# A change to a kernel

A Trainium2 kernel in raw Bass. Each change is traced through the code before it is run; then its result is given, and at the end why.

## The inputs

From the reference program:

~~~python
D_MODEL = 1024
BATCH = 1
SEQ = 1024
DEPTH = 1
D_MIX = 1024
HEAD_DIM = 64
BLOCK = 128
A_HEADS = 8
A_KV_HEADS = 2
A_REP = A_HEADS // A_KV_HEADS
A_WIDTH = A_HEADS * HEAD_DIM
WINDOW = 128
B_HEADS = 8
B_NOPE = 64
B_ROPE = 32
B_V = 64
B_WIDTH = B_HEADS * B_V
Q_LORA = 384
KV_LORA = 256
ROPE_BASE = 10000.0
EPS = 1e-6
IN_SIZES = (
    A_WIDTH,
    A_KV_HEADS * HEAD_DIM,
    A_KV_HEADS * HEAD_DIM,
    A_WIDTH,
    Q_LORA,
    KV_LORA,
    B_ROPE,
    B_WIDTH,
)
IN_COLS = int(sum(IN_SIZES))
kernel_name = "hymba_swa_sink_alibi_mla_encoder"
_drawn_inputs = setup_inputs
def setup_inputs(seed: int = 0) -> dict:
    key = jax.random.key(seed)
    ks = jax.random.split(key, 12)
    f32 = jnp.float32
    x = jax.random.normal(ks[0], (BATCH, SEQ, D_MODEL), f32)
    norm_mix = 1.0 + 0.01 * jax.random.normal(ks[1], (DEPTH, D_MODEL), f32)
    w_in = jax.random.normal(ks[2], (DEPTH, D_MODEL, IN_COLS), f32) * D_MODEL ** -0.5
    attn_sink = 0.5 * jax.random.normal(ks[3], (DEPTH, A_HEADS), f32)
    q_a_norm = 1.0 + 0.01 * jax.random.normal(ks[4], (DEPTH, Q_LORA), f32)
    w_uq = jax.random.normal(ks[5], (DEPTH, Q_LORA, B_HEADS * (B_NOPE + B_ROPE)), f32) * Q_LORA ** -0.5
    kv_a_norm = 1.0 + 0.01 * jax.random.normal(ks[6], (DEPTH, KV_LORA), f32)
    w_ukv = jax.random.normal(ks[7], (DEPTH, KV_LORA, B_HEADS * (B_NOPE + B_V)), f32) * KV_LORA ** -0.5
    w_out = jax.random.normal(ks[8], (DEPTH, D_MIX, D_MODEL), f32) * D_MIX ** -0.5
    final_norm = 1.0 + 0.01 * jax.random.normal(ks[9], (D_MODEL,), f32)
    return {"x": x, "norm_mix": norm_mix, "w_in": w_in, "attn_sink": attn_sink,
            "q_a_norm": q_a_norm, "w_uq": w_uq, "kv_a_norm": kv_a_norm, "w_ukv": w_ukv,
            "w_out": w_out, "final_norm": final_norm}
def setup_inputs(seed=0):
    import zlib
    import numpy as np
    out = dict(_drawn_inputs(seed))
    spreads = {}
    factors = {'norm_mix': 8.0, 'attn_sink': 8.0, 'q_a_norm': 8.0, 'kv_a_norm': 8.0, 'final_norm': 5.694}
    for name, (base, spread) in spreads.items():
        noise = np.random.default_rng([zlib.crc32(name.encode()), seed]).standard_normal(out[name].shape)
        drawn = base * np.exp(spread * noise) if base else spread * noise
        out[name] = __import__('jax').numpy.asarray(drawn.astype(out[name].dtype))
    for name, factor in factors.items():
        out[name] = (out[name] * factor).astype(out[name].dtype)
    return out
~~~

## The kernel

This version passes the check below. Parts that the changes do not touch are left out, as marked.

~~~python
from contextlib import ExitStack
import numpy as np
import concourse.bass as bass
from concourse import mybir
F32 = mybir.dt.float32
F32R = mybir.dt.float32r
ALU = mybir.AluOpType
ACT = mybir.ActivationFunctionType
AX = mybir.AxisListType
P = 128
SEQ = 1024
D = 1024
NT = SEQ // P
KT = D // P
HALF = 512
# ... lines 16 to 19 left out
ROPE = 32
HR = ROPE // 2
QK = HD + ROPE
QL = 384
KVL = 256
QLT = QL // P
KVLT = KVL // P
LT = QLT + KVLT
A_SCALE = HD ** -0.5
B_SCALE = QK ** -0.5
EPS = 1e-6
MASKED = 1e30
QA, KA, VA, GA, CQ = 0, 512, 640, 768, 1280
# ... lines 33 to 40 stand in the diff
def f(ap):
    return ap.bitcast(F32)
def encoder(nc, x, norm_mix, w_in, attn_sink, q_a_norm, w_uq, kv_a_norm, w_ukv, w_out, final_norm,
            rope_nat, rope_q, dist, out):
    q_scr = nc.dram_tensor("q_nope_scratch", [HEADS * HD, SEQ], F32, kind="Internal").ap()
    qr_scr = nc.dram_tensor("q_rope_scratch", [2, P, SEQ], F32, kind="Internal").ap()
    k_scr = nc.dram_tensor("k_nope_scratch", [HEADS * HD, SEQ], F32, kind="Internal").ap()
    kr_scr = nc.dram_tensor("k_rope_scratch", [ROPE, SEQ], F32, kind="Internal").ap()
    v_scr = nc.dram_tensor("v_scratch", [SEQ, HEADS * HD], F32, kind="Internal").ap()
    with ExitStack() as ctx:
        def sem(name):
            return ctx.enter_context(nc.semaphore(name))
        def at(name, kb, shape, dt=F32):
            return nc.alloc_sbuf_tensor_at(name, shape, dt, offset=BASE + int(kb * 1024))
        ident = at("ident", 0, [P, P])
        stat = at("stat", 0.5, [P, 96])
        sinkb = at("sinkb", 0.875, [P, HEADS])
        nsink = at("nsink", 0.90625, [P, HEADS])
        hT_hi = at("hT_hi", 1, [P, KT, SEQ], F32R)
        hT_lo = at("hT_lo", 33, [P, KT, SEQ], F32R)
        wn_hi = at("wn_hi", 65, [P, KT, NW], F32R)
        wn_lo = at("wn_lo", 90, [P, KT, NW], F32R)
        wn_raw = at("wn_raw", 115, [P, 3, NW])
        x_in = at("x_in", 124.5, [P, 2, D])
# ... lines 65 to 70 stand in the diff
        kr_t = at("kr_t", 154, [P, 4, NT, HR])
        r_nat = at("r_nat", 156, [P, 2, NT, HR])
        vA = at("vA", 157, [P, NT, GROUPS, P], F32R)
        latT_hi = at("latT_hi", 165, [P, LT, SEQ], F32R)
        latT_lo = at("latT_lo", 185, [P, LT, SEQ], F32R)
        uq_raw = at("uq_raw", 115, [P, QLT, HEADS, QK])
# ... lines 77 to 83 left out
        stage = at("stage", 89, [P, 4, HALF])
        r_tmp = at("r_tmp", 97, [P, 4, HALF])
# ... lines 86 to 90 left out
        w_raw = at("w_raw", 115, [P, 2, KT, P])
        w_hi = at("w_hi", 124.5, [P, 2, KT, P], F32R)
        w_lo = at("w_lo", 132.5, [P, 2, KT, P], F32R)
        distb = at("distb", 140.5, [P, 3 * P])
        p_w = at("p_w", 142, [P, 2, REP, 3 * P])
        ol_w = at("ol_w", 154, [HD, HALF])
        pT_wh = at("pT_wh", 197, [P, 2, HALF], F32R)
        pT_wl = at("pT_wl", 201, [P, 2, HALF], F32R)
        Y = at("Y", 165, [P, KT, SEQ])
        pT_hi = at("pT_hi", 1, [P, 2, NT, HALF], F32R)
        pT_lo = at("pT_lo", 33, [P, 2, NT, HALF], F32R)
# ... lines 102 to 106 left out
        ol_b = at("ol_b", 113, [HD, HALF])
# ... lines 108 to 111 left out
        wo_raw = at("wo_raw", 148.5, [P, 4, D])
        o_b = at("o_b", 197, [P, 2, HALF])
        OUT_KB = {"y_hi": (65, 73, 81, 5, 69, 37, 21, 53), "y_lo": (97, 101, 124.5, 9, 77, 41, 25, 57),
                  "wo_hi": (115, 105, 89, 13, 85, 45, 29, 61), "wo_lo": (119, 109, 1, 33, 93, 17, 49, 128.5)}
        y_hi, y_lo, wo_hi, wo_lo = ([at(f"{n}{k}", kb, [P, SEQ], F32R) for k, kb in enumerate(OUT_KB[n])]
                                    for n in ("y_hi", "y_lo", "wo_hi", "wo_lo"))
        x_r = at("x_r", 132.5, [P, 2, D])
        o_n = at("o_n", 140.5, [P, 2, D])
# ... lines 120 to 125 stand in the diff
            return stat[:, c:c + 4]
        nm_b, sum_b, r_b = stat[:, 40:44], stat[:, 44:48], stat[:, 32:36]
        ps = ctx.enter_context(nc.psum_tensor("ps", [P, 8, HALF], F32))
        s_id = sem("ident_ready")
        s_gmix, s_glat, s_rnat, s_rq, s_sink, s_dist, s_gfin = (
            sem(n) for n in ("g_mix_in", "g_lat_in", "rope_nat_in", "rope_q_in", "sink_in", "dist_in",
                             "g_fin_in"))
        s_x = [sem(f"x_in{i}") for i in range(2)]
        s_wn = [sem(f"wn_in{i}") for i in range(3)]
        s_chain = sem("dve_chain")
# ... lines 136 to 141 stand in the diff
        s_lT, s_lhi, s_latT = sem("lat_transposed"), sem("latT_hi_ready"), sem("latT_ready")
        s_krr = sem("k_rope_ready")
        s_uqi, s_ukvi = sem("uq_in"), sem("ukv_in")
        s_uqh, s_uq, s_ukvh, s_ukv = sem("uq_hi_ready"), sem("uq_ready"), sem("ukv_hi_ready"), sem("ukv_ready")
        s_up, s_upa, s_upd = sem("up_done"), sem("up_copied_act"), sem("up_copied_dve")
        s_st = [sem(f"stage_stored{i}") for i in range(4)]
        s_w = [sem(f"w_in{i}") for i in range(2)]
        s_wh, s_wr = sem("w_hi_ready"), sem("w_ready")
        s_g, s_ga, s_ge = sem("gated_done"), sem("gated_act"), sem("gated_evacuated")
        s_ws, s_wm, s_wnm, s_we, s_wrd, s_wp = (sem(n) for n in (
            "w_scores", "w_max", "w_negmax", "w_exp", "w_recip", "w_probs_pool"))
        s_wpd = sem("w_probs_dve")
        s_wT, s_wTh, s_wTl, s_wpv, s_wol, s_wo, s_wy = (sem(n) for n in (
            "w_transposed", "w_pT_hi", "w_pT_lo", "w_pv", "w_o_lo", "w_o", "w_y"))
        s_h0, s_h0l = sem("head0_hi"), sem("head0_split")
        s_vr, s_krl, s_qki = sem("v_raw_in"), sem("k_rope_in"), sem("qk_raw_in")
        s_sph, s_sph2, s_sp, s_sp2 = sem("qk_hi_split"), sem("v_hi_split"), sem("qk_split"), sem("v_split")
        s_bs, s_bm, s_be, s_br, s_bp = (sem(n) for n in (
            "b_scores", "b_negmax", "b_exp", "b_recip", "b_probs"))
        s_bT, s_bTh, s_bTl, s_bpv, s_bol, s_bo, s_by = (sem(n) for n in (
            "b_transposed", "b_pT_hi", "b_pT_lo", "b_pv", "b_o_lo", "b_o", "b_y"))
        s_woi = [sem(f"wo_in{i}") for i in range(4)]
        s_yh, s_yl, s_woh, s_wol2 = sem("y_hi_ready"), sem("y_ready"), sem("wo_hi_ready"), sem("wo_ready")
        s_o01 = sem("first_tiles_split")
        s_xr = [sem(f"x_again{i}") for i in range(2)]
        s_op, s_oadd, s_oss, s_ogain, s_ovar, s_orms, s_orstd, s_on0, s_on1 = (sem(n) for n in (
            "out_projected", "out_added", "out_ssq", "out_gained", "out_var", "out_rms", "out_rstd", "out_half0",
            "out_half1"))
        s_out = [sem(f"out_stored{i}") for i in range(2)]
# ... lines 171 to 188 left out
        M_COLS = [KA] + [QA + P * i for i in range(4)] + [GA + P * i for i in range(4)] \
            + [GB + P * i for i in range(4)]
        NM = len(M_COLS)
        N_WIN_JOB = 2 * (NM - 5)
        def beside(s):
            if s == 0:
                return N_WIN_JOB, range(KT)
# ... lines 196 to 204 left out
        B_GROUPS = B_UNITS // 4
        def nat_banks(t):
            return 2 + 2 * (t % 3), 3 + 2 * (t % 3)
        block = ctx.enter_context(nc.Block())
        @block.sync
# ... lines 210 to 239 stand in the diff
            sp.dma_start(ukv_raw[:, :, :, :],
                         w_ukv.rearrange("(k p) (h c) -> p k h c", p=P, c=P)).then_inc(s_ukvi, 16)
            sp.dma_start(r_q[:, :, :], rope_q).then_inc(s_rq, 16)
            def load_w(m):
                if m >= 2:
# ... lines 245 to 252 left out
            for j, (kind, t, h) in enumerate(UP):
                wait_up_copied(sp, j)
                src, cols = stage[:, j % 4, :], slice(h * HALF, (h + 1) * HALF)
                if kind == "r":
                    dst = qr_scr[t, :, cols]
                elif kind == "q":
                    dst = q_scr[t * P:(t + 1) * P, cols]
                elif kind == "kr":
                    dst, src = kr_scr[:, cols], stage[0:ROPE, j % 4, :]
                elif kind == "k":
                    dst = k_scr[t * P:(t + 1) * P, cols]
# ... lines 264 to 266 left out
            sp.wait_ge(s_hT, 2 * NT)
# ... lines 268 to 298 left out
            sp.dma_start(g_fin[:, :], final_norm.partition_broadcast(P)).then_inc(s_gfin, 16)
# ... lines 300 to 310 left out
            for t in range(NT):
                for c in range(2):
                    sp.wait_ge((s_on0, s_on1)[c], t + 1)
                    cols = slice(c * HALF, (c + 1) * HALF)
                    sp.dma_start(out[t * P:(t + 1) * P, cols], o_n[:, t % 2, cols]).then_inc(s_out[t % 2], 16)
# ... lines 316 to 320 left out
        def _(pool):
            def split(raw, hi, lo, done_hi, n_hi, done):
                nc.gpsimd.tensor_scalar(hi, raw, 1.0, 1.0, ALU.mult, ALU.mult).then_inc(done_hi, 1)
                pool.wait_ge(done_hi, n_hi)
                last = nc.gpsimd.tensor_tensor(lo, raw, f(hi), ALU.subtract)
                if done is not None:
                    last.then_inc(done, 1)
                return last
            nc.gpsimd.memset(ident[:, :], 0.0).then_inc(s_id, 1)
            pool.wait_ge(s_id, 1)
# ... lines 331 to 338 stand in the diff
                for k in range(QLT):
                    for dst, c, w in ((slice(0, 4), 0, HD), (4, HD, HR), (5, HD + HR, HR)):
                        hi, lo = uq_hi[:, k, dst, :], uq_lo[:, k, dst, :]
                        if w == HD:
                            hi, lo = (a.rearrange("p a (b c) -> p (a b) c", c=w) for a in (hi, lo))
# ... lines 344 to 346 left out
                        if part == 0:
                            last = nc.gpsimd.tensor_scalar(hi, raw, 1.0, 1.0, ALU.mult, ALU.mult)
                        else:
                            last = nc.gpsimd.tensor_tensor(lo, raw, f(hi), ALU.subtract)
# ... lines 351 to 354 left out
            for part in range(2):
                for k in range(KVLT):
                    for hi, lo, c in ((uk_hi, uk_lo, 0), (uv_hi, uv_lo, HD)):
                        raw = ukv_raw[:, k, :, c:c + HD]
                        if part == 0:
                            last = nc.gpsimd.tensor_scalar(hi[:, k, :, :], raw, 1.0, 1.0, ALU.mult, ALU.mult)
                        else:
                            last = nc.gpsimd.tensor_tensor(lo[:, k, :, :], raw, f(hi[:, k, :, :]), ALU.subtract)
# ... lines 363 to 365 left out
            def split_w(m):
# ... lines 367 to 371 left out
                split(w_raw[:, m % 2, :, :], w_hi[:, m % 2, :, :], w_lo[:, m % 2, :, :], s_wh, m + 1, s_wr)
            def probs_w(u):
                pool.wait_ge(s_wrd, u + 1)
                w = len(w_keys(u)) * P
                for r in range(POOL_R):
                    nc.gpsimd.tensor_scalar(p_w[:, u % 2, r, 0:w], p_w[:, u % 2, r, 0:w], w_col(5, u)[:, r:r + 1],
                                            0.5, ALU.mult, ALU.mult).then_inc(s_wp, 1)
            def gate_w(u):
# ... lines 380 to 386 left out
                nc.gpsimd.tensor_tensor(y, y, o_w[:, u % 2, :, :], ALU.mult).then_inc(s_wy, 1)
            for m in range(NM - 3):
                split_w(m)
            for s in range(W_UNITS + 2):
                if s < W_UNITS:
                    probs_w(s)
                if s == W_UNITS:
                    pool.wait_ge(s_h0, 1)
                    nc.gpsimd.tensor_tensor(k_lo[:, 0, :], k_raw[:, :], f(k_hi[:, 0, :]),
                                            ALU.subtract).then_inc(s_h0l, 1)
# ... lines 397 to 400 left out
            def split_piece(h, i):
                hp = h % 2
                if i in (0, 3):
# ... lines 404 to 408 left out
                    nc.gpsimd.tensor_scalar(hi[:, hp, :], raw[:, :], 1.0, 1.0, ALU.mult,
                                            ALU.mult).then_inc(s_sph, 1)
                elif i < 6:
# ... lines 412 to 415 left out
                    last = nc.gpsimd.tensor_tensor(lo[:, hp, c], raw[:, c], f(hi[:, hp, c]), ALU.subtract)
                    if i in (2, 5):
                        last.then_inc(s_sp, 1)
                elif i == 7:
# ... lines 420 to 424 left out
                    split(raw, vB[:, hp, :, 0:HD], vB[:, hp, :, HD:P], s_sph2, h + 1, s_sp2)
            def probs_b(U):
                pool.wait_ge(s_br, U + 1)
                nc.gpsimd.tensor_scalar(p_b[:, (U + 1) % 4, :], p_b[:, (U + 1) % 4, :], r_b[:, U % 4:U % 4 + 1], 0.5,
                                        ALU.mult, ALU.mult).then_inc(s_bp, 1)
            def gate_b(j, c):
# ... lines 431 to 433 left out
                y = Y[:, 4 + j, c * HALF:(c + 1) * HALF]
                nc.gpsimd.tensor_tensor(y, y, o_b[:, c, :], ALU.mult).then_inc(s_by, 1)
            def wo_hi_k(k):
                pool.wait_ge(s_woi[k % 4], 16 * (k // 4 + 1))
                nc.gpsimd.tensor_scalar(wo_hi[k][:, :], wo_raw[:, k % 4, :], 1.0, 1.0, ALU.mult, ALU.mult) \
                    .then_inc(s_woh, 1)
            def first_piece(k, i):
                cols = slice((i + 1) % 2 * HALF, ((i + 1) % 2 + 1) * HALF)
# ... lines 442 to 445 left out
                elif i < 3:
                    pool.wait_ge(s_woh, k + 1)
                    nc.gpsimd.tensor_tensor(wo_lo[k][:, cols], wo_raw[:, k % 4, cols], f(wo_hi[k][:, cols]),
                                            ALU.subtract)
                else:
                    pool.wait_ge(s_yh, k + 1)
                    last = nc.gpsimd.tensor_tensor(y_lo[k][:, cols], Y[:, k, cols], f(y_hi[k][:, cols]),
                                                   ALU.subtract)
# ... lines 454 to 476 left out
        def _(act):
            def h_hi(t):
                for a in range(2):
                    act.wait_ge(s_xT, 2 * t + a + 1)
                    nc.scalar.activation(hT_hi[:, 4 * a:4 * a + 4, t * P:(t + 1) * P],
                                         ps[:, a, :].rearrange("p (k c) -> p k c", c=P),
# ... lines 483 to 501 stand in the diff
                                     ps[:, 0, :].rearrange("p (k c) -> p k c", c=P), ACT.Copy)
                nc.scalar.activation(latT_hi[:, 4, t * P:(t + 1) * P], ps[:, 1, 0:P],
                                     ACT.Copy).then_inc(s_lhi, 1)
            for t in range(NT):
                a, b = nat_banks(t)
                act.wait_ge(s_pA, t + 1)
                nc.scalar.activation(vA[:, t, :, 0:HD], ps[:, a, 0:P].rearrange("p (g c) -> p g c", c=HD),
# ... lines 509 to 520 stand in the diff
                nc.scalar.activation(lrms, lvar, ACT.Sqrt).then_inc(s_lrms, 1)
            lat_hi(NT - 2)
            lat_hi(NT - 1)
            for j, (kind, t, h) in enumerate(UP):
                if kind in BY_DVE:
                    continue
# ... lines 527 to 529 left out
                n = ROPE if kind == "kr" else P
                if kind == "q":
                    nc.scalar.activation(stage[:, j % 4, :], ps[:, UP_BANK[j % 8], :], ACT.Copy,
                                         scale=B_SCALE).then_inc(s_upa, 1)
                else:
                    nc.scalar.activation(stage[0:n, j % 4, :], ps[0:n, UP_BANK[j % 8], :],
                                         ACT.Copy).then_inc(s_upa, 1)
            def evac_g(g):
                m, cols, bank = g // 2, slice(g % 2 * HALF, (g % 2 + 1) * HALF), g_bank(g)
                act.wait_ge(s_g, g + 1)
                if m == 0:
                    wait_all_stored(act)
                    for q in range(GROUPS):
                        for half in (0, HD):
                            last = nc.scalar.activation(k_hi2[half:half + HD, q, cols],
                                                        ps[HD * q:HD * (q + 1), bank, :], ACT.Copy)
                elif m < 5:
                    for q in range(2):
                        h = 2 * (m - 1) + q
                        last = nc.scalar.activation(q_st[0:HD, h, cols], ps[HD * q:HD * (q + 1), bank, :],
                                                    ACT.Copy, scale=-A_SCALE / SLOPE[h])
                else:
                    last = nc.scalar.activation(Y[:, m - 5, cols], ps[:, bank, :], ACT.Tanh, scale=0.5)
                last.then_inc(s_ga, 1)
            def exp_w(u, r):
# ... lines 555 to 557 left out
                nc.scalar.activation(p, p, ACT.Exp, bias=w_col(0, u)[:, r:r + 1], scale=-1.0,
                                     accum_out=w_col(3, u)[:, r:r + 1])
# ... lines 560 to 562 left out
            def pT_w_hi(c):
# ... lines 564 to 566 left out
                nc.scalar.activation(pT_wh[:, c % 2, :], ps[:, 4 + c % 2, :], ACT.Copy).then_inc(s_wTh, 1)
            def o_w_lo(u):
# ... lines 569 to 571 left out
                nc.scalar.activation(ol_w[:, :], ps[HD:P, 7, :], ACT.Copy).then_inc(s_wol, 1)
            for g in range(N_WIN_JOB):
                evac_g(g)
            def head0_hi():
# ... lines 576 to 578 left out
                nc.scalar.activation(k_hi[:, 0, :], k_raw[:, :], ACT.Copy).then_inc(s_h0, 1)
                nc.scalar.activation(q_hi[:, 0, :], q_raw[:, :], ACT.Copy).then_inc(s_h0, 1)
# ... lines 581 to 602 left out
            def exp_b(U):
# ... lines 604 to 607 left out
                nc.scalar.activation(p_b[:, (U + 1) % 4, :], ps[:, b:b + 2, :].rearrange("p b c -> p (b c)"), ACT.Exp,
                                     bias=nm_b[:, U % 4:U % 4 + 1],
                                     accum_out=sum_b[:, U % 4:U % 4 + 1]).then_inc(s_be, 1)
            def pT_b_hi(U, a):
# ... lines 612 to 615 left out
                nc.scalar.activation(pT_hi[:, G % 2, 4 * a:4 * a + 4, U % 4 * P:(U % 4 + 1) * P],
                                     ps[:, 4 + a, :].rearrange("p (k c) -> p k c", c=P),
                                     ACT.Copy).then_inc(s_bTh, 1)
            def o_b_lo(G):
# ... lines 620 to 622 left out
                nc.scalar.activation(ol_b[:, :], ps[HD:P, 6 + G % 2, :], ACT.Copy).then_inc(s_bol, 1)
            def y_hi_part(k, c):
# ... lines 625 to 629 left out
                cols = slice(c * HALF, (c + 1) * HALF)
                last = nc.scalar.activation(y_hi[k][:, cols], Y[:, k, cols], ACT.Copy)
                if c == 1:
                    last.then_inc(s_yh, 1)
            for U in range(B_UNITS + 7):
                if U == 2:
                    act.wait_ge(s_vr, 16)
                    act.wait_ge(s_g, 2 * NM)
                    nc.scalar.activation(vB[:, 0, :, 0:HD], v_raw[:, :, 0:HD], ACT.Copy).then_inc(s_sph2, 1)
# ... lines 639 to 660 left out
            for t in range(NT):
                for c in range(2):
                    act.wait_ge(s_oadd, 2 * t + c + 1)
                    cols = slice(c * HALF, (c + 1) * HALF)
                    nc.scalar.activation(x_r[:, t % 2, cols], o_n[:, t % 2, cols], ACT.Square, scale=D ** -0.5,
                                         accum_out=oss[:, 2 * (t % 2) + c:2 * (t % 2) + c + 1]).then_inc(s_oss, 1)
                act.wait_ge(s_ovar, t + 1)
                nc.scalar.activation(rms[:, t:t + 1], var[:, t:t + 1], ACT.Sqrt).then_inc(s_orms, 1)
                act.wait_ge(s_ogain, t + 1)
                act.wait_ge(s_orstd, t + 1)
                nc.scalar.activation(o_n[:, t % 2, 0:HALF], o_n[:, t % 2, 0:HALF], ACT.Copy,
                                     scale=rstd[:, t:t + 1]).then_inc(s_on0, 1)
        @block.vector
        def _(dve):
            chain = [0]
            def link(ins):
                chain[0] += 1
                ins.then_inc(s_chain, 1)
                dve.wait_ge(s_chain, chain[0])
            def h_lo(t):
                for a in range(2):
                    dve.wait_ge(s_hhi, 2 * t + a + 1)
                    nc.vector.tensor_tensor(hT_lo[:, 4 * a:4 * a + 4, t * P:(t + 1) * P],
# ... lines 684 to 704 stand in the diff
                cols = slice(t * P, (t + 1) * P)
                nc.vector.tensor_tensor(latT_lo[:, 0:4, cols], ps[:, 0, :].rearrange("p (k c) -> p k c", c=P),
                                        f(latT_hi[:, 0:4, cols]), ALU.subtract)
                nc.vector.tensor_tensor(latT_lo[:, 4, cols], ps[:, 1, 0:P], f(latT_hi[:, 4, cols]),
                                        ALU.subtract).then_inc(s_latT, 1)
            dve.wait_ge(s_glat, 32)
            for t in range(NT):
                a, b = nat_banks(t)
                dve.wait_ge(s_va, t + 1)
                nc.vector.tensor_tensor(vA[:, t, :, HD:P], ps[:, a, 0:P].rearrange("p (g c) -> p g c", c=HD),
                                        f(vA[:, t, :, 0:HD]), ALU.subtract)
                dve.wait_ge(s_lss, t + 1)
                nc.vector.tensor_scalar(lvar[:, 0:1], lss[:, 0:1], 1.0 / QL, EPS, ALU.mult, ALU.add)
                nc.vector.tensor_scalar(lvar[:, 1:2], lss[:, 1:2], 1.0 / KVL, EPS, ALU.mult,
                                        ALU.add).then_inc(s_lvar, 1)
                if t >= 2:
# ... lines 721 to 730 stand in the diff
            lat_lo(NT - 1)
            dve.wait_ge(s_rnat, 16)
            x1, x2, cos, sin = kr_n[:, :, 0:HR], kr_n[:, :, HR:ROPE], r_nat[:, 0, :, :], r_nat[:, 1, :, :]
            for i, (a, b) in enumerate(((x1, cos), (x2, sin), (x1, sin), (x2, cos))):
                last = nc.vector.tensor_tensor(kr_t[:, i, :, :], a, b, ALU.mult)
            link(last)
            nc.vector.tensor_tensor(kr_r[:, :, 0:HR], kr_t[:, 0, :, :], kr_t[:, 1, :, :], ALU.subtract)
            nc.vector.tensor_tensor(kr_r[:, :, HR:ROPE], kr_t[:, 2, :, :], kr_t[:, 3, :, :],
                                    ALU.add).then_inc(s_krr, 1)
            dve.wait_ge(s_rq, 16)
            for j, (kind, t, h) in enumerate(UP):
                if kind == "r" and t == 1:
                    x1, x2 = ps[:, UP_BANK[(j - 1) % 8], :], ps[:, UP_BANK[j % 8], :]
                    cos, sin = (r_q[:, i, h * HALF:(h + 1) * HALF] for i in range(2))
# ... lines 745 to 749 left out
                    for i, (a, b) in enumerate(((x1, cos), (x2, sin), (x1, sin), (x2, cos))):
                        last = nc.vector.tensor_tensor(r_tmp[:, i, :], a, b, ALU.mult)
                    link(last)
                    nc.vector.tensor_tensor(stage[:, (j - 1) % 4, :], r_tmp[:, 0, :], r_tmp[:, 1, :],
                                            ALU.subtract)
                    nc.vector.tensor_tensor(stage[:, j % 4, :], r_tmp[:, 2, :], r_tmp[:, 3, :],
                                            ALU.add).then_inc(s_upd, 2)
# ... lines 757 to 760 left out
            def evac_g(g):
                m, cols, bank = g // 2, slice(g % 2 * HALF, (g % 2 + 1) * HALF), g_bank(g)
                dve.wait_ge(s_ga, g + 1)
                if m == 0:
                    for q in range(GROUPS):
                        for half in (0, HD):
                            last = nc.vector.tensor_tensor(k_lo2[half:half + HD, q, cols],
                                                           ps[HD * q:HD * (q + 1), bank, :],
                                                           f(k_hi2[half:half + HD, q, cols]), ALU.subtract)
                elif m < 5:
                    for q in range(2):
                        h = 2 * (m - 1) + q
                        last = nc.vector.scalar_tensor_tensor(
                            out=q_st[HD:P, h, cols], in0=ps[HD * q:HD * (q + 1), bank, :],
                            scalar=-A_SCALE / SLOPE[h], in1=f(q_st[0:HD, h, cols]), op0=ALU.mult,
                            op1=ALU.subtract)
                else:
                    last = nc.vector.scalar_tensor_tensor(out=Y[:, m - 5, cols], in0=Y[:, m - 5, cols],
                                                          scalar=1.0, in1=ps[:, bank, :], op0=ALU.add,
                                                          op1=ALU.mult)
                last.then_inc(s_ge, 1)
            def max_w(u, r):
# ... lines 783 to 788 left out
                nc.vector.tensor_tensor_reduce(out=p_w[:, u % 2, r, 0:w], in0=distb[:, c0:c0 + w],
                                               in1=ps[:, r, 0:w], scale=SLOPE[h],
                                               scalar=nsink[:, h:h + 1], op0=ALU.add, op1=ALU.min,
                                               accum_out=w_col(0, u)[:, r:r + 1]).then_inc(s_wm, 1)
            def sink_w(u):
                g = u % GROUPS
                dve.wait_ge(s_wm, REP * (u + 1))
                nc.vector.tensor_tensor(w_col(2, u), w_col(0, u), nsink[:, REP * g:REP * (g + 1)],
                                        ALU.subtract).then_inc(s_wnm, 1)
# ... lines 798 to 808 left out
            def pT_w_lo(c):
                dve.wait_ge(s_wTh, c + 1)
                nc.vector.tensor_tensor(pT_wl[:, c % 2, :], ps[:, 4 + c % 2, :], f(pT_wh[:, c % 2, :]),
                                        ALU.subtract).then_inc(s_wTl, 1)
# ... lines 813 to 826 left out
            def head0_lo():
                dve.wait_ge(s_h0, 2)
                nc.vector.tensor_tensor(q_lo[:, 0, :], q_raw[:, :], f(q_hi[:, 0, :]), ALU.subtract).then_inc(s_h0l, 1)
# ... lines 830 to 865 left out
            def pT_b_lo(U, a):
                dve.wait_ge(s_bTh, 2 * U + a + 1)
                at_ = (slice(None), U // 4 % 2, slice(4 * a, 4 * a + 4), slice(U % 4 * P, (U % 4 + 1) * P))
                nc.vector.tensor_tensor(pT_lo[at_], ps[:, 4 + a, :].rearrange("p (k c) -> p k c", c=P),
                                        f(pT_hi[at_]), ALU.subtract).then_inc(s_bTl, 1)
            def o_b_sum(G):
# ... lines 872 to 875 left out
                nc.vector.tensor_tensor(o_b[q:q + HD, G % 2, :], ps[0:HD, 6 + G % 2, :], ol_b[:, :],
                                        ALU.add).then_inc(s_bo, 1)
            def out_lo(k):
                dve.wait_ge(s_yh, k + 1)
                nc.vector.tensor_tensor(y_lo[k][:, :], Y[:, k, :], f(y_hi[k][:, :]), ALU.subtract).then_inc(s_yl, 1)
                dve.wait_ge(s_woh, k + 1)
                nc.vector.tensor_tensor(wo_lo[k][:, :], wo_raw[:, k % 4, :], f(wo_hi[k][:, :]),
                                        ALU.subtract).then_inc(s_wol2, 1)
            for U in range(B_UNITS + 7):
                if 1 <= U <= B_UNITS:
                    recip_b(U - 1)
                if U == 2:
                    dve.wait_ge(s_sph2, 1)
                    nc.vector.tensor_tensor(vB[:, 0, :, HD:P], v_raw[:, :, 0:HD], f(vB[:, 0, :, 0:HD]),
                                            ALU.subtract).then_inc(s_sp2, 1)
# ... lines 891 to 901 left out
            for k in range(4, KT):
                out_lo(k)
            dve.wait_ge(s_gfin, 16)
            for t in range(NT):
                for c in range(2):
                    cols = slice(c * HALF, (c + 1) * HALF)
# ... lines 908 to 912 left out
                    nc.vector.tensor_tensor(o_n[:, t % 2, cols], ps[:, 2 * (t % 4) + c, :],
                                            x_r[:, t % 2, cols], ALU.add).then_inc(s_oadd, 1)
                    if c == 0:
                        dve.wait_ge(s_oss, 2 * t + 1)
                        nc.vector.tensor_tensor(o_n[:, t % 2, cols], o_n[:, t % 2, cols], g_fin[:, cols],
                                                ALU.mult).then_inc(s_ogain, 1)
                dve.wait_ge(s_oss, 2 * t + 2)
                nc.vector.tensor_scalar(var[:, t:t + 1], oss[:, 2 * (t % 2):2 * (t % 2) + 1],
                                        oss[:, 2 * (t % 2) + 1:2 * (t % 2) + 2], EPS, ALU.add,
                                        ALU.add).then_inc(s_ovar, 1)
                dve.wait_ge(s_orms, t + 1)
                nc.vector.reciprocal(rstd[:, t:t + 1], rms[:, t:t + 1]).then_inc(s_orstd, 1)
                dve.wait_ge(s_orstd, t + 1)
                nc.vector.scalar_tensor_tensor(out=o_n[:, t % 2, HALF:], in0=o_n[:, t % 2, HALF:],
                                               scalar=rstd[:, t:t + 1], in1=g_fin[:, HALF:], op0=ALU.mult,
                                               op1=ALU.mult).then_inc(s_on1, 1)
        @block.tensor
        def _(pe):
            def three(o, a_hi, a_lo, b_hi, b_lo, first, last):
                nc.tensor.matmul(o, a_hi, b_hi, start=first, stop=False)
# ... lines 933 to 940 stand in the diff
                        c = 4 * a + k
                        last = nc.tensor.transpose(ps[:, a, k * P:(k + 1) * P], x_n[:, t % 2, c * P:(c + 1) * P],
                                                   ident[:, :])
                    last.then_inc(s_xT, 1)
            def natural(t, c, ks):
# ... lines 946 to 951 stand in the diff
                    last.then_inc((s_pA, s_pB)[c], 1)
            def turn_lat(t):
                pe.wait_ge(s_lat, t + 1)
                if t == 0:
                    pe.wait_ge(s_hT, 2 * NT)
                else:
                    pe.wait_ge(s_latT, t)
                for k in range(LT):
# ... lines 960 to 983 stand in the diff
                natural(t, 0, range(KT))
                if t == 3:
                    turn_lat(0)
                natural(t, 1, range(KT))
                turn_lat(t - 2)
            for j, (kind, t, h) in enumerate(UP):
                o = ps[:, UP_BANK[j % 8], :]
                cols = slice(h * HALF, (h + 1) * HALF)
# ... lines 992 to 1006 left out
                if kind in ("r", "q"):
                    c = 4 + t if kind == "r" else t
                    for k in range(QLT):
                        last = three(o, uq_hi[:, k, c, :], uq_lo[:, k, c, :], latT_hi[:, k, cols],
                                     latT_lo[:, k, cols], k == 0, k == QLT - 1)
                elif kind == "kr":
                    for i in range(4):
                        last = nc.tensor.transpose(o[0:ROPE, i * P:(i + 1) * P], kr_r[:, 4 * h + i, :], ident[:, :])
                elif kind == "k":
                    for k in range(KVLT):
                        wh, wl = (a[:, k, 2 * t:2 * t + 2, :].rearrange("p a c -> p (a c)") for a in (uk_hi, uk_lo))
                        last = three(o, wh, wl, latT_hi[:, QLT + k, cols], latT_lo[:, QLT + k, cols],
                                     k == 0, k == KVLT - 1)
                else:
                    toks = slice(t * P, (t + 1) * P)
# ... lines 1022 to 1026 left out
            def gated(g, ks):
                m, cols = g // 2, slice(g % 2 * HALF, (g % 2 + 1) * HALF)
                if ks[0] == 0:
# ... lines 1030 to 1034 left out
                for k in ks:
                    last = three(ps[:, g_bank(g), :], w_hi[:, m % 2, k, :], w_lo[:, m % 2, k, :],
                                 hT_hi[:, k, cols], hT_lo[:, k, cols], k == 0, k == KT - 1)
                if ks[-1] == KT - 1:
# ... lines 1039 to 1088 left out
            for s in range(W_UNITS + 1):
                g, ks = beside(s)
# ... lines 1091 to 1100 left out
                ks = ks[len(ks) // 2:]
# ... lines 1102 to 1209 left out
~~~

## The check

Each version is built for the chip and then run in the instruction-level simulator with its race detector on. The run must end, and the outputs must be finite and agree with the reference within bounds. A version can fail by a data race, a semaphore race, a deadlock, NaN or inf, wrong values, a read of memory that it has not written, or a refusal by the build. The simulator fills memory that was never written with NaN and refuses most reads of bytes that still belong to an earlier tile.

## Change 1, to the kernel above

~~~diff
--- before.py
+++ after.py
@@ -33,8 +33,8 @@
 CKV = CQ + QL
 KR = CKV + KVL
 GB = KR + ROPE
-NA = P + KVL + ROPE
-NW = NA + QL
+NA = P + QL
+NW = NA + KVL + ROPE
 BASE = 16512
 POOL_R = 3
 SLOPE = [2.0 ** -(h + 1) for h in range(HEADS)]
@@ -65,6 +65,8 @@
         x_n = at("x_n", 132.5, [P, 2, D])
         g_mix = at("g_mix", 140.5, [P, D])
         g_lat = at("g_lat", 144.5, [P, QL + KVL])
+        g_row = at("g_row", 201, [KT, P])
+        g_col = at("g_col", 204, [P, KT])
         lat = at("lat", 147, [P, 2, QL + KVL])
         kr_n = at("kr_n", 152, [P, NT, ROPE])
         kr_r = at("kr_r", 153, [P, NT, ROPE])
@@ -120,6 +122,7 @@
         g_fin = at("g_fin", 201, [P, D])
         oss = stat[:, 36:40]
         ssq, var, rms, rstd = (stat[:, 8 * i:8 * i + 8] for i in range(4))
+        sq_b = stat[:, 48:49]
         lss, lvar, lrms, lrstd = (stat[:, 32 + 2 * i:34 + 2 * i] for i in range(4))
         def w_col(kind, u):
             c = 48 + 24 * (u % 2) + 4 * kind
@@ -136,6 +139,7 @@
         s_ssq, s_var, s_rms, s_xn = sem("ssq_ready"), sem("var_ready"), sem("rms_ready"), sem("xn_ready")
         s_xT, s_hhi, s_hT = sem("xT_done"), sem("hT_hi_ready"), sem("hT_ready")
         s_wnh, s_wnr = sem("wn_hi_ready"), sem("wn_ready")
+        s_grow, s_gcol, s_gT, s_gb = sem("g_row_in"), sem("g_col_ready"), sem("g_turned"), sem("g_broadcast")
         s_pA, s_pB = sem("natA_done"), sem("natB_done")
         s_va, s_lss, s_lvar, s_lrms, s_lat = (sem(n) for n in (
             "va_hi_ready", "lat_ssq_ready", "lat_var_ready", "lat_rms_ready", "lat_ready"))
@@ -210,30 +214,36 @@
         def _(sp):
             def load_x(t):
                 if t >= 2:
-                    sp.wait_ge(s_xn, t - 1)
+                    sp.wait_ge(s_xn, 2 * (t - 1))
                 sp.dma_start(x_in[:, t % 2, :], x[t * P:(t + 1) * P, :]).then_inc(s_x[t % 2], 16)
             def load_wn(k):
                 if k >= 3:
-                    sp.wait_ge(s_wnr, k - 2)
+                    sp.wait_ge(s_wnr, 2 * (k - 2))
                 rows = w_in[k * P:(k + 1) * P, :]
+                sp.dma_start(wn_raw[:, k % 3, P:NW], rows[:, CQ:GB]).then_inc(s_wn[k % 3], 16)
                 sp.dma_start(wn_raw[:, k % 3, 0:P], rows[:, VA:VA + P]).then_inc(s_wn[k % 3], 16)
-                sp.dma_start(wn_raw[:, k % 3, P:NA], rows[:, CKV:CKV + KVL + ROPE]).then_inc(s_wn[k % 3], 16)
-                sp.dma_start(wn_raw[:, k % 3, NA:NW], rows[:, CQ:CQ + QL]).then_inc(s_wn[k % 3], 16)
             load_x(0)
-            sp.dma_start(g_mix[:, :], norm_mix.partition_broadcast(P)).then_inc(s_gmix, 16)
+            sp.dma_start(g_row[:, :], norm_mix.rearrange("(k c) -> k c", c=P)).then_inc(s_grow, 16)
+            load_wn(0)
             load_x(1)
-            load_wn(0)
             load_wn(1)
+            load_wn(2)
             load_x(2)
-            load_wn(2)
-            for t in range(3, NT):
-                load_wn(t)
-                load_x(t)
+            load_wn(3)
+            load_x(3)
+            load_wn(4)
+            load_wn(5)
+            load_x(4)
+            load_wn(6)
+            load_x(5)
+            load_wn(7)
+            load_x(6)
+            load_x(7)
             sp.dma_start(g_lat[:, 0:QL], q_a_norm.partition_broadcast(P)).then_inc(s_glat, 16)
             sp.dma_start(g_lat[:, QL:QL + KVL], kv_a_norm.partition_broadcast(P)).then_inc(s_glat, 16)
             sp.dma_start(r_nat[:, :, :, :], rope_nat).then_inc(s_rnat, 16)
             sp.dma_start(sinkb[:, :], attn_sink.partition_broadcast(P)).then_inc(s_sink, 16)
-            sp.wait_ge(s_wnr, KT)
+            sp.wait_ge(s_wnr, 2 * KT)
             sp.dma_start(uq_raw[:, :, :, :],
                          w_uq.rearrange("(k p) (h c) -> p k h c", p=P, c=QK)).then_inc(s_uqi, 16)
             sp.wait_ge(s_pB, NT)
@@ -331,8 +341,10 @@
             nc.gpsimd.affine_select(out=ident[:, :], in_=ident[:, :], compare_op=ALU.not_equal, fill=1.0,
                                     base=0, pattern=[[-1, P]], channel_multiplier=1).then_inc(s_id, 1)
             for k in range(KT):
-                pool.wait_ge(s_wn[k % 3], 48 * (k // 3 + 1))
-                split(wn_raw[:, k % 3, :], wn_hi[:, k, :], wn_lo[:, k, :], s_wnh, k + 1, s_wnr)
+                pool.wait_ge(s_wnh, k + 1)
+                for w0, w1 in ((0, NA), (NA, NW)):
+                    nc.gpsimd.tensor_tensor(wn_lo[:, k, w0:w1], wn_raw[:, k % 3, w0:w1], f(wn_hi[:, k, w0:w1]),
+                                            ALU.subtract).then_inc(s_wnr, 1)
             pool.wait_ge(s_uqi, 16)
             pool.wait_ge(s_xT, 2 * NT)
             for part in range(2):
@@ -483,19 +495,51 @@
                                          ACT.Copy).then_inc(s_hhi, 1)
             act.wait_ge(s_id, 2)
             nc.scalar.activation(oss[:, 0:1], ident[:, 0:1], ACT.Sqrt)
-            for t in range(NT):
-                if t == 3:
-                    h_hi(t - 1)
+            def square_x(t):
                 act.wait_ge(s_x[t % 2], 16 * (t // 2 + 1))
                 if t >= 2:
                     act.wait_ge(s_xT, 2 * (t - 1))
-                nc.scalar.activation(x_n[:, t % 2, :], x_in[:, t % 2, :], ACT.Square,
-                                     accum_out=ssq[:, t:t + 1]).then_inc(s_ssq, 1)
+                if t == 0:
+                    nc.scalar.activation(x_n[:, 0, 0:HALF], x_in[:, 0, 0:HALF], ACT.Square, scale=D ** -0.5,
+                                         accum_out=ssq[:, 0:1]).then_inc(s_ssq, 1)
+                else:
+                    nc.scalar.activation(x_n[:, t % 2, :], x_in[:, t % 2, :], ACT.Square,
+                                         accum_out=ssq[:, t:t + 1]).then_inc(s_ssq, 1)
                 act.wait_ge(s_var, t + 1)
                 nc.scalar.activation(rms[:, t:t + 1], var[:, t:t + 1], ACT.Sqrt).then_inc(s_rms, 1)
-                if t >= 1 and t != 3:
-                    h_hi(t - 1)
-            h_hi(NT - 1)
+            def wn_hi_k(k):
+                act.wait_ge(s_wn[k % 3], 32 * (k // 3 + 1))
+                nc.scalar.activation(wn_hi[:, k, :], wn_raw[:, k % 3, :], ACT.Copy).then_inc(s_wnh, 1)
+            def keep_g(a):
+                act.wait_ge(s_xn, a + 1)
+                nc.scalar.activation(g_mix[:, a * HALF:(a + 1) * HALF], ps[:, 6 + a, :],
+                                     ACT.Copy).then_inc(s_gmix, 1)
+            square_x(0)
+            wn_hi_k(0)
+            keep_g(0)
+            h_hi(0)
+            keep_g(1)
+            square_x(1)
+            wn_hi_k(1)
+            h_hi(1)
+            wn_hi_k(2)
+            square_x(2)
+            wn_hi_k(3)
+            h_hi(2)
+            wn_hi_k(4)
+            square_x(3)
+            wn_hi_k(5)
+            square_x(4)
+            h_hi(3)
+            wn_hi_k(6)
+            square_x(5)
+            h_hi(4)
+            wn_hi_k(7)
+            square_x(6)
+            h_hi(5)
+            square_x(7)
+            h_hi(6)
+            h_hi(7)
             def lat_hi(t):
                 act.wait_ge(s_lT, t + 1)
                 nc.scalar.activation(latT_hi[:, 0:4, t * P:(t + 1) * P],
@@ -509,12 +553,12 @@
                                      ACT.Copy)
                 if t >= 2:
                     act.wait_ge(s_lT, t - 1)
-                nc.scalar.activation(lat[:, t % 2, QL:QL + KVL], ps[:, a, P:P + KVL], ACT.Square,
-                                     accum_out=lss[:, 1:2])
-                nc.scalar.activation(kr_n[:, t, :], ps[:, a, P + KVL:NA], ACT.Copy).then_inc(s_va, 1)
+                nc.scalar.activation(lat[:, t % 2, 0:QL], ps[:, a, P:NA], ACT.Square,
+                                     accum_out=lss[:, 0:1]).then_inc(s_va, 1)
                 act.wait_ge(s_pB, t + 1)
-                nc.scalar.activation(lat[:, t % 2, 0:QL], ps[:, b, 0:QL], ACT.Square,
-                                     accum_out=lss[:, 0:1]).then_inc(s_lss, 1)
+                nc.scalar.activation(kr_n[:, t, :], ps[:, b, KVL:KVL + ROPE], ACT.Copy)
+                nc.scalar.activation(lat[:, t % 2, QL:QL + KVL], ps[:, b, 0:KVL], ACT.Square,
+                                     accum_out=lss[:, 1:2]).then_inc(s_lss, 1)
                 if t >= 2:
                     lat_hi(t - 2)
                 act.wait_ge(s_lvar, t + 1)
@@ -684,21 +728,40 @@
                                             ps[:, a, :].rearrange("p (k c) -> p k c", c=P),
                                             f(hT_hi[:, 4 * a:4 * a + 4, t * P:(t + 1) * P]),
                                             ALU.subtract).then_inc(s_hT, 1)
-            for t in range(NT):
-                if t == 3:
-                    h_lo(t - 1)
-                dve.wait_ge(s_ssq, t + 1)
-                nc.vector.tensor_scalar(var[:, t:t + 1], ssq[:, t:t + 1], 1.0 / D, EPS, ALU.mult,
-                                        ALU.add).then_inc(s_var, 1)
+            def norm_x(t):
+                if t == 0:
+                    dve.wait_ge(s_x[0], 16)
+                    link(nc.vector.tensor_tensor_reduce(out=x_n[:, 0, HALF:], in0=x_in[:, 0, HALF:],
+                                                        in1=x_in[:, 0, HALF:], scale=1.0 / D, scalar=EPS,
+                                                        op0=ALU.mult, op1=ALU.add, accum_out=sq_b))
+                    dve.wait_ge(s_ssq, 1)
+                    nc.vector.tensor_tensor(var[:, 0:1], ssq[:, 0:1], sq_b, ALU.add).then_inc(s_var, 1)
+                else:
+                    dve.wait_ge(s_ssq, t + 1)
+                    nc.vector.tensor_scalar(var[:, t:t + 1], ssq[:, t:t + 1], 1.0 / D, EPS, ALU.mult,
+                                            ALU.add).then_inc(s_var, 1)
                 dve.wait_ge(s_rms, t + 1)
                 link(nc.vector.reciprocal(rstd[:, t:t + 1], rms[:, t:t + 1]))
-                if t == 0:
-                    dve.wait_ge(s_gmix, 16)
-                nc.vector.scalar_tensor_tensor(out=x_n[:, t % 2, :], in0=x_in[:, t % 2, :],
-                                               scalar=rstd[:, t:t + 1], in1=g_mix[:, :], op0=ALU.mult,
-                                               op1=ALU.mult).then_inc(s_xn, 1)
-                if t >= 1 and t != 3:
-                    h_lo(t - 1)
+                for a in range(2):
+                    cols = slice(a * HALF, (a + 1) * HALF)
+                    if t == 0:
+                        dve.wait_ge(s_gb, a + 1)
+                        gain = ps[:, 6 + a, :]
+                    else:
+                        dve.wait_ge(s_gmix, a + 1)
+                        gain = g_mix[:, cols]
+                    nc.vector.scalar_tensor_tensor(out=x_n[:, t % 2, cols], in0=x_in[:, t % 2, cols],
+                                                   scalar=rstd[:, t:t + 1], in1=gain, op0=ALU.mult,
+                                                   op1=ALU.mult).then_inc(s_xn, 1)
+            dve.wait_ge(s_gT, 1)
+            nc.vector.tensor_copy(g_col[:, :], ps[:, 3, 0:KT]).then_inc(s_gcol, 1)
+            for t in range(4):
+                norm_x(t)
+                if t < 3:
+                    h_lo(t)
+            for t in range(4, NT):
+                norm_x(t)
+                h_lo(t - 1)
             h_lo(NT - 1)
             def lat_lo(t):
                 dve.wait_ge(s_lhi, t + 1)
@@ -721,10 +784,10 @@
                     lat_lo(t - 2)
                 dve.wait_ge(s_lrms, t + 1)
                 link(nc.vector.reciprocal(lrstd, lrms))
-                nc.vector.scalar_tensor_tensor(out=lat[:, t % 2, 0:QL], in0=ps[:, b, 0:QL],
+                nc.vector.scalar_tensor_tensor(out=lat[:, t % 2, 0:QL], in0=ps[:, a, P:NA],
                                                scalar=lrstd[:, 0:1], in1=g_lat[:, 0:QL], op0=ALU.mult,
                                                op1=ALU.mult)
-                nc.vector.scalar_tensor_tensor(out=lat[:, t % 2, QL:QL + KVL], in0=ps[:, a, P:P + KVL],
+                nc.vector.scalar_tensor_tensor(out=lat[:, t % 2, QL:QL + KVL], in0=ps[:, b, 0:KVL],
                                                scalar=lrstd[:, 1:2], in1=g_lat[:, QL:QL + KVL],
                                                op0=ALU.mult, op1=ALU.mult).then_inc(s_lat, 1)
             lat_lo(NT - 2)
@@ -933,8 +996,8 @@
                 nc.tensor.matmul(o, a_hi, b_lo, start=False, stop=False)
                 return nc.tensor.matmul(o, a_lo, b_hi, start=False, stop=last)
             def turn_x(t):
-                pe.wait_ge(s_xn, t + 1)
                 for a in range(2):
+                    pe.wait_ge(s_xn, 2 * t + a + 1)
                     if t >= 1:
                         pe.wait_ge(s_hT, 2 * t - 1 + a)
                     for k in range(4):
@@ -946,6 +1009,12 @@
                 w0, w1 = ((0, NA), (NA, NW))[c]
                 toks = slice(t * P, (t + 1) * P)
                 for k in ks:
+                    if t < 3 and c == 0 and k in (0, 4):
+                        pe.wait_ge(s_hT, 2 * t + 1 + k // 4)
+                    if t == 0 or (t == 1 and k < 3):
+                        pe.wait_ge(s_wnr, 2 * k + c + 1)
+                    if t == 2 and c == 0 and k == 0:
+                        pe.wait_ge(s_gmix, 2)
                     last = three(ps[:, nat_banks(t)[c], 0:w1 - w0], hT_hi[:, k, toks], hT_lo[:, k, toks],
                                  wn_hi[:, k, w0:w1], wn_lo[:, k, w0:w1], k == 0, k == KT - 1)
                 if ks[-1] == KT - 1:
@@ -960,24 +1029,40 @@
                     last = nc.tensor.transpose(ps[:, k // 4, k % 4 * P:(k % 4 + 1) * P],
                                                lat[:, t % 2, k * P:(k + 1) * P], ident[:, :])
                 last.then_inc(s_lT, 1)
-            pe.wait_ge(s_id, 2)
-            turn_x(0)
-            turn_x(1)
-            for k in range(KT - 2):
-                for t in range(3):
-                    if k == 0:
-                        pe.wait_ge(s_hT, 2 * (t + 1))
-                    pe.wait_ge(s_wnr, k + 1)
+            def both(t, ks):
+                for k in ks:
                     for c in range(2):
                         natural(t, c, range(k, k + 1))
-                    if k == 0 and t == 0:
-                        turn_x(2)
-                if k >= 1:
-                    turn_x(2 + k)
-            pe.wait_ge(s_wnr, KT)
-            for t in range(3):
-                for c in range(2):
-                    natural(t, c, range(KT - 2, KT))
+            def spin(n):
+                for _ in range(n):
+                    nc.tensor.transpose(ps[:, 2, 0:P], ident[:, :], ident[:, :])
+            pe.wait_ge(s_id, 2)
+            spin(8)
+            pe.wait_ge(s_grow, 16)
+            nc.tensor.transpose(ps[:, 3, 0:KT], g_row[:, :], ident[0:KT, 0:KT]).then_inc(s_gT, 1)
+            pe.wait_ge(s_gcol, 1)
+            for a in range(2):
+                for k in range(4):
+                    last = nc.tensor.transpose(ps[:, 6 + a, k * P:(k + 1) * P],
+                                               g_col[:, 4 * a + k:4 * a + k + 1].to_broadcast([P, P]), ident[:, :])
+                last.then_inc(s_gb, 1)
+            spin(4)
+            turn_x(0)
+            both(0, (0,))
+            turn_x(1)
+            both(0, (1,))
+            both(1, (0, 1))
+            both(0, (2,))
+            both(1, (2,))
+            turn_x(2)
+            both(0, (3,))
+            both(1, (3,))
+            both(2, range(4))
+            turn_x(3)
+            for k in range(4, KT):
+                for t in range(3):
+                    both(t, (k,))
+                turn_x(k)
             for t in range(3, NT):
                 pe.wait_ge(s_hT, 2 * (t + 1))
                 pe.wait_ge(s_lat, t - 2)
~~~

### Trace

1. Inventory, in diff order.
- Constants: NA = 128+384 = 512, NW = 512+256+32 = 800.
- New SBUF: `g_row` [8,128] at 201 KB, `g_col` [128,8] at 204 KB. New `sq_b` is stat column 48.
- New semaphores: `s_grow`, `s_gcol`, `s_gT`, `s_gb`.
- SP: two loads per `wn_raw` slot instead of three, new load order, thresholds doubled on `s_xn` and `s_wnr`.
- Pool: only the low part of `wn`, in two column pieces.
- ACT: makes `wn_hi`, copies the gain from banks 6 and 7 to `g_mix`, has a hand-written order, and swaps the latent halves between banks a and b.
- DVE: copies `g_col`, does half the tile 0 square sum, writes `x_n` in halves, swaps latents.
- PE: gain transposes, spins into bank 2, new waits and order.

2. Layout. `rows[:, CQ:GB]` is 1280 to 1952, 672 columns, and `P:NW` is 672. Columns 0:128 are V, 128:512 the q latent, 512:768 the kv latent, 768:800 the rope key. Projection c=0 gives 512 fp32, exactly one 2 KiB bank. In c=1, kv is `ps[:, b, 0:KVL]` and rope is `KVL:KVL+ROPE`. ACT and DVE use the same slices, and lss column 0 goes with `1.0 / QL`. `wn_hi` stays 8*800*4 = 25 KiB, 65 to 90. Consistent.

3. Does the new SBUF alias something live? `latT_lo` spans 185 to 205 KB and covers both. Its writer is DVE in `lat_lo`. DVE has waited `s_gT` (the PE read of `g_row` is finished) and `s_gb` 2 (the reads of `g_col` are finished) long before. `g_mix` keeps its 4 KiB; Pool's later query-weight split waits `s_xT` 16, which follows `s_xn` 16 and so every read of `x_in` and `g_mix`. stat column 48 next belongs to `w_col(0,0)`, also written by DVE much later.

4. Is the gain correct? `g_row[k,c]` = g[128k+c]. Its transpose into bank 3 is [128,8], with identity [8,8]. The column k broadcast along the free dimension, transposed, puts g[128k+p] at column p on every partition. Four per bank fill banks 6 and 7. All operands are fp32, so the transposes keep fp32. The broadcast moves along the free dimension and dim 0 still steps one row. `norm_mix` was fed to `partition_broadcast` to fill [P, D], so it is one-dimensional and the rearrange fits.

5. Banks 6 and 7. DVE reads bank 6 after `s_gb` 1 while PE may fill bank 7: different banks. ACT `keep_g(0)` waits `s_xn` 1, `keep_g(1)` waits 2, so each reads after DVE has left that bank. Token tile 2 projects into 6 and 7; does it overtake? `if t == 2 and c == 0 and k == 0: pe.wait_ge(s_gmix, 2)` closes that. Bank 3: PE waits `s_gcol` before going on. Spins hit bank 2, which nobody else reads then, and the first projection starts a fresh group with `start`; PE matmuls complete in program order.

6. Tile 0 variance. ACT sums (x/32)^2 over 512 columns; DVE's reduce sums x*x/1024 over the rest, starting from EPS. Is the scale applied after op0? `max_w` uses the same form for (dist+score)*SLOPE; for a product its place is immaterial anyway. The sum is mean+EPS. `link` orders `sq_b` before its use. ACT writes `x_n` 0:512 and DVE 512:1024, disjoint; DVE's overwrite follows `s_rms`. DVE reads `x_in` after its own wait on `s_x[0]` 16, and load 2 waits `s_xn` 2, so no other increment can meet that wait. An immediate start value instead of a column is the only unfamiliar operand.

7. x slots. Load t waits `2 * (t - 1)`: t=2 wants 2, t=7 wants 12, the completed halves of tile t-2. ACT's square at t waits `s_xT` 2(t-1), so the old transposes are done. `turn_x` waits 2t+a+1, and `s_hT` 2t-1+a frees bank a. t=7 wants xn 15, 16 and hT 13, 14. Right.

8. wn slots. Load k waits 2(k-2): k=3 wants 2, k=7 wants 10. Pool waits `s_wnh`, so both readers of the slot have finished. Two loads of 16 give 32 per use; the next pair on that semaphore is issued only after ACT's wait passed. PE waits 2k+c+1 for t=0; for t=1 the waits at k<3 repeat these, and at k=3 and above tile 0 comes first on PE. Tile 2 follows as well.

9. hT readiness. Waits at k=0 (2t+1) and k=4 (2t+2), c=0, precede every use; c=1 follows on PE. Tiles 3 and up keep `s_hT` 2(t+1). hT_hi is covered since DVE waits `s_hhi` before `s_hT`.

10. Deadlock, early. ACT: square 0, wn 0, keep 0, h_hi 0, keep 1, square 1, wn 1, h_hi 1. PE `turn_x(0)` needs xn 1, 2 only, and DVE needs `s_gb`, issued before. `both(0,(0,))` needs wnr 2, from wn 0. `turn_x(1)` needs xn 4 and hT 2: norm 1 follows keep 1, h_lo 0 follows h_hi 0. `both(0,(2,))` needs wnr 6: ACT's wn 2 follows h_hi 1, whose transposes are already behind on PE. `both(0,(3,))` needs wn 3, after square 2; SP issues load_wn(3) after load_x(2), needing xn 2 and wnr 2.

11. Deadlock, middle. DVE runs norm 3, norm 4, then h_lo 3; ACT has square 3, wn 5, square 4, h_hi 3. Square 4 needs xT 6 and load_x(4) at xn 6, preceded on SP by load_wn(5) at wnr 6: all reached. `turn_x(3)` needs hT 6, from h_lo 2, before norm 3. `turn_x(4)` needs xn 10 and hT 8: h_lo 3 follows norm 4.

12. Deadlock, end. wn 6 needs load at wnr 8; square 5 needs xn 8, xT 8. wn 7 needs wnr 10; square 6 xn 10, xT 10. Square 7 needs xT 12, and ACT places it after h_hi 5; `turn_x(7)` needs xn 16 and hT 14, where h_hi 6 waits only xT 14. Then h_hi 7 and h_lo 7. Closes.

13. Latent phase. `s_va` now rises after the Square of bank a, so ACT has left bank a when DVE reads it; ACT then reads b while DVE reads a. After `s_lss` DVE has both. ACT waits `s_lvar` before going round, so lss column 0 is not overwritten early. The `s_lT` wait stands before the first Square, which covers both halves of `lat`. `kr_n` is written before the lss increment. PE's reuse of the banks waits `s_lat` t-2.

14. Left-out lines could hold other waits on changed counts; none of the printed ones is stale, with `s_wnr` at 2*KT before `uq_raw`.

15. Weighing. No fault was found. The riskiest new access is PSUM banks 6 and 7, shared by PE, DVE and ACT, closed by `pe.wait_ge(s_gmix, 2)`. Remaining doubt lies in builder acceptance of the broadcast transpose and the immediate start value. A pass is expected.

Verdict before the run: it passes the check (chance of passing: 87 in 100).

### Result

The version passed the check. It also gave the right result on a Trainium2 chip.

## Why change 1 passed

A near version failed with a data race:

~~~text
PsumBankConflict: PSUM bank conflict (core 0): DVE READ(ps) and the earlier Activation READ(ps) both use PSUM bank 2, partitions 0-31, and nothing orders them: the earlier instruction is Activation instruction #45 and engine DVE is only synchronized with Activation instructions through #44.
Prior Instruction I-1009 : ACT Activation out=[dt.float32@lat_64_set:[[1280, 128], [1, 384]], dt.float32@stat_50_set+32:[[96, 128], [1, 1]]] in=[dt.float32@ps_set+1152:[[4096, 128], [1, 384]], 0, 1, 0] func=ActivationFunctionType.Square 
[cut]
~~~

From that version to this one:

~~~diff
--- before.py
+++ after.py
@@ -551,8 +551,9 @@
                 act.wait_ge(s_pA, t + 1)
                 nc.scalar.activation(vA[:, t, :, 0:HD], ps[:, a, 0:P].rearrange("p (g c) -> p g c", c=HD),
-                                     ACT.Copy).then_inc(s_va, 1)
+                                     ACT.Copy)
                 if t >= 2:
                     act.wait_ge(s_lT, t - 1)
-                nc.scalar.activation(lat[:, t % 2, 0:QL], ps[:, a, P:NA], ACT.Square, accum_out=lss[:, 0:1])
+                nc.scalar.activation(lat[:, t % 2, 0:QL], ps[:, a, P:NA], ACT.Square,
+                                     accum_out=lss[:, 0:1]).then_inc(s_va, 1)
                 act.wait_ge(s_pB, t + 1)
                 nc.scalar.activation(kr_n[:, t, :], ps[:, b, KVL:KVL + ROPE], ACT.Copy)
~~~

The place most easily broken is the projection bank `a`, which ACT and DVE both read. DVE waits `s_va` at `t + 1`, then subtracts `f(vA[:, t, :, 0:HD])` from `ps[:, a, 0:P]`. In the kernel before the change, the increment sat on the `kr_n` copy, ACT's last read of bank `a`. The swap moves `kr_n` to bank `b`, so the last ACT read of `a` is now the Square of `ps[:, a, P:NA]`, and `accum_out=lss[:, 0:1]).then_inc(s_va, 1)` puts the increment there.

The near version had it on the `vA` copy. Its message names the Activation Square at `ps_set+1152` with 384 columns: 2·512 + 128, bank 2 from column P. Tiles 0, 3 and 6 all use bank 2, but 43 ACT instructions stand before the latent loop, so #44 is the `vA` copy and #45 the Square of t = 0. DVE was ordered only through the instruction before it. The DVE read is likely the `vA` subtraction; the message does not name it.

Disjoint columns do not help: the Trainium skill's PSUM page states that ScalarE and VectorE reads of one bank and quadrant at once collide. The checker's message applies the same rule. After that, ACT reads only bank `b` until `s_lss`, while DVE reads `a`. DVE's reads of `b` follow `s_lss`, whose increment is on ACT's last read of `b`.

The trace in hindsight. The forecast was right. Step 13 decided it: `s_va` rises after the Square of bank a, so ACT has left it when DVE reads. Recounted: the `x_in` and `wn_raw` thresholds (12 for `load_x(7)`, 10 for `load_wn(7)`), `s_hT` 13 and 14 for `turn_x(7)`, and the column split 512 and 288 all hold.

Step 15 calls banks 6 and 7 the riskiest access; the near version's run shows bank 2 at t = 0 as a proven hazard, which step 13 had already closed. The pass settles the two open doubts there: the build accepts the broadcast transpose and the immediate start value. Step 14 left waits in the left-out lines open; the pass shows none of them breaks this run.

To carry over. When a change moves the data read from a PSUM bank, find each engine's last read of that bank again and check that the increment the other engine waits on sits on that read or on a later compute instruction of the same engine, or comes behind a wait or an explicit drain that covers that read, even where both only read and their columns are disjoint.
